# A change to a kernel

A Trainium2 kernel in raw Bass. Each change is traced through the code before it is run; then its result is given, and at the end why.

## The inputs

From the reference program:

~~~python
D_MODEL = 1024
BATCH = 1
SEQ = 256
DEPTH = 2
BLOCK = 128
HEAD_DIM = 64
N_HEADS_FOX = 16
N_HEADS_DIL = 16
WIDTH_FOX = N_HEADS_FOX * HEAD_DIM
WIDTH_DIL = N_HEADS_DIL * HEAD_DIM
DIL_PATTERNS = ((128, 1), (512, 4), (2048, 16))
N_HEADS_RET = 4
RET_QK_DIM = 256
RET_V_DIM = 512
RET_CHUNK = 128
ROT_BASE = 10000.0
EPS = 1e-6
NEG = -1e30
N_EVEN = (DEPTH + 1) // 2
N_ODD = DEPTH // 2
EVEN_IN = 4 * WIDTH_FOX + N_HEADS_FOX + 4 * WIDTH_DIL
EVEN_MIX = WIDTH_FOX + WIDTH_DIL
ODD_IN = 2 * N_HEADS_RET * RET_QK_DIM + 2 * N_HEADS_RET * RET_V_DIM
ODD_MIX = N_HEADS_RET * RET_V_DIM
f32 = jnp.float32
N_HEADS = 8
N_KV = 2
HPG = N_HEADS // N_KV
ATTN_W = N_HEADS * HEAD_DIM
KV_W = N_KV * HEAD_DIM
CONV_CH = D_MODEL - ATTN_W
CONV_W = 3
D_MIX = ATTN_W + CONV_CH
CMP_BLOCK = 32
CMP_STRIDE = 16
CMP_HIDDEN = 256
SEL_BLOCK = 64
SEL_TOPN = 16
WINDOW = 512
WIN_QBLOCK = 128
SEL_QCHUNK = 64
D_FF = 2816
N_EXPERTS = 8
TOP_K = 2
D_FF_EXPERT = 1408
N_DENSE = (DEPTH + 1) // 2
def setup_inputs(seed=0):
    out = dict(first_inputs(seed))
    for name, value in second_inputs(seed + 1).items():
        if name != "x":
            out[name + "_2"] = value
    return out
def setup_inputs(seed=0):
    import zlib
    import numpy as np
    out = dict(_drawn_inputs(seed))
    spreads = {}
    factors = {'even_norm': 4.29, 'cmp_pos_2': 4.638, 'cmp_b1_2': 8.0, 'cmp_b2_2': 8.0, 'odd_norm': 8.0}
    for name, (base, spread) in spreads.items():
        noise = np.random.default_rng([zlib.crc32(name.encode()), seed]).standard_normal(out[name].shape)
        drawn = base * np.exp(spread * noise) if base else spread * noise
        out[name] = jnp.asarray(drawn.astype(out[name].dtype))
    for name, factor in factors.items():
        out[name] = (out[name] * factor).astype(out[name].dtype)
    return out
~~~

## The kernel

This version passes the check below. Parts that the changes do not touch are left out, as marked.

~~~python
from contextlib import ExitStack
import numpy as np
import concourse.bass as bass
from concourse import mybir
P = 128
S = 256
NT = S // P
D = 1024
KD = D // P
SLOT = 2048
RING = 3
HD = 64
AHEAD = 3
HF = 16
RH, RQK, RV = 4, 256, 512
NH, NKV = 8, 2
NCMP = 15
CB, CS = 32, 16
DEPTH = 2
FT = 22
NE = 8
# ... lines 22 to 39 left out
MOE = 143
# ... lines 41 to 53 left out
N_EXTRA = O_SIN + S
# ... lines 55 to 95 left out
class Ticks:
    def __init__(self, eng, sem):
        self.eng, self.sem, self.n = eng, sem, 0
    def __call__(self, ins):
        ins.then_inc(self.sem, 1)
        self.n += 1
    def sync(self):
        self.eng.wait_ge(self.sem, self.n)
def build(nc, a, out):
    ctx = ExitStack()
    with ctx:
        def sb(name, shape, dt=F32):
            return ctx.enter_context(nc.sbuf_tensor(name, shape, dt))
        def sem(name):
            return ctx.enter_context(nc.semaphore(name))
        raw = [sb(f"raw{j}", [P, SLOT]) for j in range(RING)]
        w_hi = [sb(f"w_hi{j}", [P, SLOT], F32R) for j in range(RING)]
        w_lo = [sb(f"w_lo{j}", [P, SLOT], F32R) for j in range(RING)]
        x_hi, x_lo = sb("x_hi", [P, KD, S], F32R), sb("x_lo", [P, KD, S], F32R)
        y_at = nc.sbuf_base
        y_hi, y_lo = sb("y_hi", [P, FT, S], F32R), sb("y_lo", [P, FT, S], F32R)
        y_spare = [nc.alloc_sbuf_tensor_at(f"y_spare{j}", [P, FT, S], F32, offset=y_at + 4 * FT * S * j) for j in range(2)]
        x = sb("x", [P, NT, D])
# ... lines 119 to 125 stand in the diff
        stat = sb("stat", [P, 2 * AHEAD, 6])
        tiny = sb("tiny", [P, 256])
        part = sb("part", [P, 2, 512])
        extra = sb("extra", [P, N_EXTRA])
        def view(at, shape):
            n = int(np.prod(shape))
            names = " ".join("abc"[:len(shape)])
            return arena[:, at:at + n].rearrange(f"p ({names}) -> p {names}", **dict(zip("abc", shape)))
        qT, kT = view(0, (KD, S)), view(2048, (KD, S))
        v = view(4096, (NT, D))
        oT = view(6144, (KD, S))
        z = view(0, (NT, D))
        xT = view(2048, (KD, S))
        row = view(4096, (2, D))
        rq, rk = view(0, (RH, 2, S)), view(2048, (RH, 2, S))
        rv = view(4096, (NT, 2 * D))
        sq = view(0, (4, S))
        skd = view(1024, (2, NKV, S))
        sv = view(2048, (NT, 2, P))
        xc = view(2560, (2, 16, NKV * NCMP))
        soT = view(3520, (8, S))
        cu = view(5568, (4, S))
        cz = view(6592, (4, S + 2))
        small_raw = view(6144, (KD, NSMALL))
        w2 = view(7624, (2, 2, 128))
        assert 7624 + 512 <= 8192
        xc_hi, xc_lo = (t[:, 8:12, :].rearrange("p a b -> p (a b)")[:, 0:960]
                        .rearrange("p (a b c) -> p a b c", a=2, b=16) for t in (y_hi, y_lo))
        hid = extra[:, 0:120].rearrange("p (a b c) -> p a b c", a=2, b=2)
        kc2 = extra[:, 120:150]
        hid_rows = extra[0:2 * NCMP, 512:1024]
        vc2 = extra[0:NCMP, 160:288].rearrange("p (a b) -> p a b", a=2)
        gates = extra[:, 288:336].rearrange("p (a b) -> p a b", a=NT)
        c8 = part[:, 0, 0:S]
        g_ps = [ctx.enter_context(nc.psum_tensor(f"g_ps{j}", [P, 512], F32)) for j in range(3)]
        a_ps = [ctx.enter_context(nc.psum_tensor(f"a_ps{j}", [P, 512], F32)) for j in range(4)]
        o_ps = ctx.enter_context(nc.psum_tensor("o_ps", [P, 512], F32))
# ... lines 163 to 173 stand in the diff
        def gate_view(s):
            flat = prob[:, :, :].rearrange("p a b -> p (a b)")
            return flat[:, (s % 3) * 512:(s % 3 + 1) * 512]
        oyT = view(0, (16, S))
        def hidden_at(m):
            return part[:, m % 8 // 4, (m % 4) * P:(m % 4 + 1) * P]
        ident = const[:, C_ID:C_ID + P]
        raw_in = [sem(f"raw_in{j}") for j in range(RING)]
        hi_done, lo_done = sem("hi_done"), sem("lo_done")
        used = sem("used")
        g_free = [sem(f"g_free{j}") for j in range(3)]
        const_in, vec_in, small_in, x_in = sem("const_in"), sem("vec_in"), sem("small_in"), sem("x_in")
        extra_in, rows_in, w2_in, final_in = sem("extra_in"), sem("rows_in"), sem("w2_in"), sem("final_in")
        small_hi_done, small_done = sem("small_hi_done"), sem("small_done")
        act_own, dve_own, pool_own = sem("act_own"), sem("dve_own"), sem("pool_own")
        n_z, root_in, root_done = sem("n_z"), sem("root_in"), sem("root_done")
        n_tr, n_ev, n_hi, n_lo, h_done = sem("n_tr"), sem("n_ev"), sem("n_hi"), sem("n_lo"), sem("h_done")
        narrow_full = sem("narrow_full")
        f_in, f_exp, f_ln, f_log, f_cum, f_c8 = (sem("f_" + n) for n in ("in", "exp", "ln", "log", "cum", "c8"))
        sc_full, mx_done, ex_done, over_done = (sem(n) for n in ("sc_full", "mx_done", "ex_done", "over_done"))
        tr_done, pv_done, o_free = (sem(n) for n in ("tr_done", "pv_done", "o_free"))
        pt_done = [sem("pt_even"), sem("pt_odd")]
        gate_done, y_made, y_split = sem("gate_done"), sem("y_made"), sem("y_split")
        r_sc, r_dec, r_out, r_norm, r_tr, r_hi, r_lo = (
            sem("r_" + n) for n in ("sc", "dec", "out", "norm", "tr", "hi", "lo"))
        r_y, r_ev = sem("r_y"), sem("r_ev")
        z_pad, xc_made, xc_hi_done, xc_split = sem("z_pad"), sem("xc_made"), sem("xc_hi_done"), sem("xc_split")
        hid_copied, hid_turned, kv_full, kc_done, gates_done = (
            sem(n) for n in ("hid_copied", "hid_turned", "kv_full", "kc_done", "gates_done"))
# ... lines 203 to 208 stand in the diff
        g_slots = [s for a0, n in ([(0, 32), (40, 24), (91, 22)]
                                   + [(L_IN[l] + c, n) for l in range(DEPTH) for c, n in ((0, 7), (I_W1, 1), (I_W1 + 3, 1), (I_C, 4))]
                                   + [(MOE + 33 * i, 22) for i in range(PAIRS)]) for s in range(a0, a0 + n)]
        g_nth = {s: sum(1 for r in g_slots if r < s and r % 3 == s % 3) for s in g_slots}
        A_L = (16, 28)
        Y_L, Y_FFN = (8, 8 + 6 + FT), 8 + 6
# ... lines 215 to 217 left out
        oT2 = view(4096, (KD, S))
# ... lines 219 to 226 left out
        def kv_turn(l):
            s = L_IN[l] + I_W1 + 3
            return s % 3, g_nth[s]
# ... lines 230 to 247 left out
        pair_g = [sum(1 for m in range(FT) if (MOE + m) % 3 == j) for j in range(3)]
# ... lines 249 to 251 left out
        T_BANK = (o_ps, a_ps[3])
# ... lines 253 to 257 left out
        from_x, from_y = (x_hi, x_lo), (y_hi, y_lo)
        @block.sync
        def _(sp):
# ... lines 261 to 273 left out
            with sp.Fori(0, more * (33 // RING)) as i:
                for j in range(RING):
                    sp.wait_ge(lo_done, N_SLOTS - RING + j + 1 + RING * i)
                    sp.dma_start(raw[(N_SLOTS + j) % RING][:, :], a["w"][MOE + j + RING * i]).then_inc(raw_in[(N_SLOTS + j) % RING], 16)
            sp.wait_ge(h_done, 6)
# ... lines 279 to 281 left out
        def _(pool):
            own = Ticks(pool, pool_own)
            pool.dma_start(small_raw, a["small"]).then_inc(small_in, 16)
            pool.dma_start(extra[:, :], a["extra"][0]).then_inc(extra_in, 16)
# ... lines 286 to 294 left out
            def split_x(i):
                for b in range(4):
                    pool.wait_ge(n_hi, 4 * i + b + 1)
                    pool.tensor_tensor(x_lo[:, 2 * b:2 * b + 2, :], xT[:, 2 * b:2 * b + 2, :],
                                       x_hi[:, 2 * b:2 * b + 2, :].bitcast(F32), ALU.subtract).then_inc(n_lo, 1)
            def split_y(made, count, src, at, n, turn=0):
# ... lines 301 to 303 left out
                pool.wait_ge(pool_own, own.n + FT * turn)
                pool.tensor_tensor(y_lo[:, at:at + n, :], src, y_hi[:, at:at + n, :].bitcast(F32),
                                   ALU.subtract).then_inc(y_split, 1)
# ... lines 307 to 310 left out
            def token_h(i, tiles=range(NT)):
# ... lines 312 to 318 left out
                ins.then_inc(h_done, 1)
# ... lines 320 to 326 left out
            pool.wait_ge(used, EV_OUT)
            pool.dma_start(extra[:, :], a["extra"][1]).then_inc(extra_in, 16)
# ... lines 329 to 332 left out
            for b in range(8):
                pool.wait_ge(r_hi, b + 1)
                pool.tensor_tensor(y_lo[:, 2 * b:2 * b + 2, :], oyT[:, 2 * b:2 * b + 2, :],
                                   y_hi[:, 2 * b:2 * b + 2, :].bitcast(F32), ALU.subtract).then_inc(r_lo, 1)
            pool.wait_ge(used, OD_OUT + 8)
            pool.dma_start(view(6144, (D,)), a["rows_final"]).then_inc(final_in, 16)
# ... lines 339 to 343 left out
            for l in range(DEPTH):
                pool.wait_ge(n_lo, 4 * (3 + 2 * l))
                pool.wait_ge(h_done, 1 + 2 * l)
# ... lines 347 to 349 left out
                pool.tensor_tensor(xc_lo, xc, xc_hi.bitcast(F32), ALU.subtract).then_inc(xc_split, 1)
                for j in range(2):
                    s = L_IN[l] + I_B + j
                    split_y(g_free[s % 3], g_nth[s] + 1, wide(j), 4 + 2 * j, 2)
                for g in range(NH // 2):
                    split_y(y_made, 8 + 4 * l + g + 1, narrow(g), g, 1)
                pool.wait_ge(used, L_WO[l] + 4)
                load_rows(3 + 2 * l)
                if l:
                    pool.dma_start(upto[:, :, :], a["extra"][0][:, E_CUM:E_CUM + NT * S]
# ... lines 360 to 363 left out
                if l == 0:
                    for m in range(FT):
                        s = FFN_IN + m
                        split_y(g_free[s % 3], g_nth[s] + 1, narrow(m), m, 1)
                    pool.wait_ge(used, FFN_DOWN + 11)
                    load_rows(4)
                    root()
# ... lines 371 to 376 stand in the diff
                    token_h(6, (0,))
        @block.tensor
        def _(pe):
            def parts_mm(ps, lhs, rhs, start, stop):
                (lh, ll), (rh, rl) = lhs, rhs
                pe.matmul(ps, lh, rh, start=start, stop=False, skip_group_check=True)
                pe.matmul(ps, lh, rl, start=False, stop=False, skip_group_check=True)
                return pe.matmul(ps, ll, rh, start=False, stop=stop, skip_group_check=True)
            def mm32(ps, lhs, rhs, start=True, stop=True):
                return pe.matmul(ps, lhs, rhs, start=start, stop=stop, skip_group_check=True)
            def turned(ps, src):
                return pe.transpose(ps, src, ident)
            def pick(pair, f):
                return [f(t) for t in pair]
            def weights(s, shape):
                kw = dict(zip("kc", shape))
                return pick((w_hi[s % RING], w_lo[s % RING]), lambda t: t[:, :].rearrange("p (k c) -> p k c", **kw))
            coming = []
            def rows_slot(s):
                pe.wait_ge(lo_done, s + 1)
                if g_nth[s] > 0:
                    pe.wait_ge(g_free[s % 3], g_nth[s])
                w = weights(s, (KD, S))
                for m in range(2):
                    for k in range(KD):
                        parts_come(k)
                        mm = parts_mm(g_ps[s % 3][:, m * S:(m + 1) * S],
                                      pick(w, lambda t: t[:, k, m * P:(m + 1) * P]),
                                      pick(from_x, lambda t: t[:, k, :]), k == 0, k == KD - 1)
                mm.then_inc(used, 1)
            def token_mm(s, ps, src, k0, first, last):
                w = weights(s, (KD, S))
                for t in range(NT):
                    for k in range(KD):
                        mm = parts_mm(ps[:, t * S:(t + 1) * S], pick(src, lambda u: u[:, k0 + k, t * P:(t + 1) * P]),
                                      pick(w, lambda u: u[:, k, :]), first and k == 0 and t == 0, last and k == KD - 1)
                return mm
            def token_slot(s):
                pe.wait_ge(lo_done, s + 1)
                if g_nth[s] > 0:
                    pe.wait_ge(g_free[s % 3], g_nth[s])
                token_mm(s, g_ps[s % 3], from_x, 0, True, True).then_inc(used, 1)
            def out_slot(s0, halves, n):
                s, c, h = s0 + n, n % 4, n // 4
                pe.wait_ge(lo_done, s + 1)
                token_mm(s, a_ps[c], from_y, KD * h, h == 0, h == halves - 1).then_inc(used, 1)
            def transposed_norm(i):
                for b in range(4):
                    for j in range(2):
                        for t in range(NT):
# ... lines 427 to 429 left out
                            tr = turned(a_ps[b][:, j * S + t * P:j * S + (t + 1) * P], z[:, t, k * P:(k + 1) * P])
                    tr.then_inc(n_tr, 1)
# ... lines 432 to 437 left out
            def narrow_product(at, n):
                for t in range(NT):
                    for k in range(KD):
                        parts_come(k)
                        mm = parts_mm(a_ps[0][:, t * 32:t * 32 + n], pick(from_x, lambda u: u[:, k, t * P:(t + 1) * P]),
                                      pick((small_hi, small_lo), lambda u: u[:, k, at:at + n]),
                                      k == 0 and t == 0, k == KD - 1)
                mm.then_inc(narrow_full, 1)
            def attention(jobs, a0, outs_read, between):
                def scores(i, jb):
# ... lines 448 to 452 left out
                    for t, (at, keys) in enumerate(spans(jb)):
                        for h in range(2):
                            mm = mm32(a_ps[h][:, at:at + keys], jb["q"][h][:, t * P:(t + 1) * P],
                                      jb["k"][h][:, 0:keys], stop=jb["fox"] is None)
                        if jb["fox"] is not None:
                            for h in range(2):
                                col = C_ID + 64 * h + jb["fox"] + h
                                mm = mm32(a_ps[h][:, at:at + keys],
                                          const[64 * h:64 * h + 64, col:col + 1].to_broadcast([64, P]),
                                          c8[64 * h:64 * h + 64, 0:keys], start=False)
                    mm.then_inc(sc_full, 1)
                def turn(i, jb):
                    n = a0 + i
                    pe.wait_ge(over_done, n + 1)
                    for h in range(2):
# ... lines 468 to 470 left out
                        if jb["mask"] == "cmp":
                            for t in range(NT):
                                tr = mm32(ps[0:NCMP, t * P:(t + 1) * P], pr[:, t * NCMP:(t + 1) * NCMP], over[:, h, t, :])
                        else:
                            for c in range(3):
                                tr = mm32(ps[:, c * P:(c + 1) * P], pr[:, c * P:(c + 1) * P], over[:, h, min(c, 1), :])
                        tr.then_inc(tr_done, 1)
                def values(i, jb):
# ... lines 479 to 484 left out
                    for t in range(len(jb["v"][0])):
                        for h in range(2):
                            out_ = o_ps[64 * h:64 * h + 64, t * P:S]
                            if jb["mask"] == "cmp":
                                mm = mm32(out_, jb["v"][h][0], probT[0:NCMP, h, 0:S])
                            else:
                                mm = mm32(out_, jb["v"][h][t], probT[:, h, t * S:S + t * P],
                                          jb["first"] and t == 0, jb["last"] and t == 1)
                    mm.then_inc(pv_done, 1)
# ... lines 494 to 514 left out
            for t in range(NT):
                mm = mm32(a_ps[1][0:HF, 0:S], tiny[:, 160 + HF * t:160 + HF * (t + 1)],
# ... lines 517 to 549 left out
            for s in range(OD_V + 5, OD_V + 8):
                pe.wait_ge(g_free[s % 3], g_nth[s] + 1)
            for h in range(RH):
# ... lines 553 to 556 left out
                for half in range(2):
                    mm = mm32(a_ps[0][:, S:S + P], rk[:, h, half, P:S], rq[:, h, half, P:S], half == 0, half == 1)
                mm.then_inc(r_sc, 1)
# ... lines 560 to 567 left out
                mm32(a_ps[2][:, :], sT[:, S:S + P], rv[:, 1, hv], False, True).then_inc(r_out, 1)
            def turn_outputs(b):
# ... lines 570 to 572 left out
                for j in range(2):
                    for t in range(NT):
                        k = 2 * b + j
                        tr = turned(T_BANK[b % 2][:, j * S + t * P:j * S + (t + 1) * P], rv[:, t, k * P:(k + 1) * P])
                tr.then_inc(r_tr, 1)
# ... lines 578 to 591 left out
            def feed_forward(s0):
                for m in range(FT):
                    rows_slot(s0 + m)
                for c in range(FT // 2):
# ... lines 596 to 599 left out
                    for k in range(2):
                        for t in range(NT):
                            for n in range(2):
                                mm = parts_mm(a_ps[2 * t + n][:, :],
# ... lines 604 to 606 left out
                    mm.then_inc(used, 1)
            transposed_norm(2)
            for l in range(DEPTH):
# ... lines 610 to 616 left out
                def compress(kind, h):
                    s, first = s0 + I_W1 + 2 * kind + h, s0 + I_W1
                    if kind == 0 and h == 0:
                        pe.wait_ge(xc_split, l + 1)
                        pe.wait_ge(g_free[first % 3], g_nth[first])
                    pe.wait_ge(lo_done, s + 1)
                    w = weights(s, (KD, S))
                    for k in range(KD):
                        mm = parts_mm(g_ps[first % 3][0:2 * NCMP, kind * S:(kind + 1) * S],
# ... lines 626 to 628 left out
                    mm.then_inc(used, 1)
                def turn_rows():
                    pe.wait_ge(hid_copied, l + 1)
                    for c in range(4):
                        tr = pe.transpose(g_ps[(s0 + I_W1) % 3][:, c * 32:c * 32 + 2 * NCMP],
                                          hid_rows[:, c * P:(c + 1) * P], ident[0:2 * NCMP, 0:2 * NCMP])
                    tr.then_inc(hid_turned, 1)
                def compressed():
# ... lines 637 to 639 left out
                    pe.wait_ge(g_free[first % 3], g_nth[first] + 1)
                    pe.wait_ge(g_free[j], nth)
                    for m in range(2):
                        mm32(g_ps[j][:, 0:30], w2[:, 0, m, :], hid[:, 0, m, :], m == 0, m == 1)
                    for g in range(NKV):
                        for m in range(2):
                            mm = mm32(g_ps[j][0:NCMP, 128 + g * HD:128 + (g + 1) * HD], hid[:, 1, m, g * NCMP:(g + 1) * NCMP],
                                      w2[:, 1, m, 0:HD], m == 0, m == 1)
                    mm.then_inc(kv_full, 1)
# ... lines 649 to 658 left out
                for s in range(s0 + 1, s0 + 4):
                    pe.wait_ge(g_free[s % 3], g_nth[s] + 1)
# ... lines 661 to 671 left out
            for k in range(KD):
                parts_come(k)
                mm = parts_mm(o_ps[0:NE, 0:S], pick((small_hi, small_lo), lambda u: u[:, k, HF + 48:HF + 48 + NE]),
                              pick(from_x, lambda u: u[:, k, :]), k == 0, k == KD - 1)
            mm.then_inc(m_logits, 1)
            pe.wait_ge(m_copied, 1)
            for t in range(NT):
                tr = pe.transpose(a_ps[0][:, 32 * t:32 * t + NE], logits[:, t * P:(t + 1) * P], ident[0:NE, 0:NE])
            tr.then_inc(narrow_full, 1)
# ... lines 681 to 683 left out
            for t in range(NT):
                for u in range(t + 1):
                    mm32(a_ps[1][:, 16 * t:16 * t + NE], upto[:, u, t * P:(t + 1) * P], on[u], u == 0, u == t)
            for u in range(NT):
                mm = mm32(a_ps[1][0:1, 32:32 + NE], upto[:, u, S - 1:S], on[u], u == 0, u == NT - 1)
            mm.then_inc(m_rank, 1)
# ... lines 690 to 707 stand in the diff
                        pe.wait_ge(m_acc, 1 + 4 * i)
                    if c >= 2:
                        pe.wait_ge(m_y, c - 1 + FT // 2 * i)
                    for m in (2 * c, 2 * c + 1):
                        j = (MOE + m) % 3
                        pe.wait_ge(g_free[j], g_nth[MOE + m] + 1 + pair_g[j] * i)
                        tr = turned(a_ps[2 + c % 2][:, (m % 2) * P:(m % 2 + 1) * P], hidden_at(m))
                    tr.then_inc(m_ytr, 1)
                for m in range(FT):
# ... lines 717 to 722 stand in the diff
                                      pick(w, lambda u: u[:, k, :]), k == 0, k == KD - 1)
                    mm.then_inc(used, 1)
                    if m % 2 and m >= 3:
                        turn_hidden((m - 3) // 2)
                for c in range(FT // 2):
                    s = MOE + FT + c
                    pe.wait_ge(lo_done, s + 1 + 33 * i)
                    pe.wait_ge(m_y, c + 1 + FT // 2 * i)
                    w = weights(s, (2, D))
# ... lines 732 to 738 stand in the diff
                        turn_hidden(FT // 2 - 1)
# ... lines 740 to 746 stand in the diff
                        gather(q, o_ps)
                pe.wait_ge(m_back, 1 + i)
                pe.wait_ge(m_osb, 4 + 4 * i)
# ... lines 750 to 757 stand in the diff
                experts(i, False)
            experts(before, True)
        @block.scalar
        def _(act):
            own = Ticks(act, act_own)
            def split_hi(s, turn, slot):
# ... lines 764 to 766 left out
                if s >= RING:
                    act.wait_ge(used, slot - RING + 1)
                act.activation(w_hi[s % RING][:, :], raw[s % RING][:, :], ACT.Copy).then_inc(hi_done, 1)
            def ahead(s, turn=0):
                split_hi(s + RING, turn, s + RING * (1 + turn))
            def copy_slot(s, dst):
                act.wait_ge(used, s + 1)
                src = g_ps[s % 3][:, :].rearrange("p (a b) -> p a b", a=2)
                act.activation(dst, src, ACT.Copy).then_inc(g_free[s % 3], 1)
                ahead(s)
            def hi_x(i):
                for b in range(4):
                    act.wait_ge(n_ev, 4 * i + b + 1)
                    act.activation(x_hi[:, 2 * b:2 * b + 2, :], xT[:, 2 * b:2 * b + 2, :], ACT.Copy).then_inc(n_hi, 1)
            def attention(jobs, a0, between):
                def exps(i, h):
                    n, slot = 2 * (a0 + i) + h, 2 * ((a0 + i) % AHEAD) + h
                    act.wait_ge(mx_done, n + 1)
                    for t, (at, keys) in enumerate(spans(jobs[i])):
                        pr = prob[:, slot, at:at + keys]
                        ins = act.activation(pr, pr, ACT.Exp, bias=stat[:, slot, t:t + 1], scale=-1.0,
                                             accum_out=stat[:, slot, 2 + t:3 + t])
                    ins.then_inc(ex_done, 1)
                def copy_odd(i):
# ... lines 791 to 795 left out
                    act.activation(probT[0:p, 1, 0:w], a_ps[3][0:p, 0:w], ACT.Copy).then_inc(pt_done[1], 1)
# ... lines 797 to 810 left out
            act.activation(small_hi[:, :, :], small_raw, ACT.Copy).then_inc(small_hi_done, 1)
            act.wait_ge(n_lo, 4)
            def even_slot(s):
                b, m = s // 12, s % 12
                act.wait_ge(used, s + 1)
                src = g_ps[s % 3][:, :].rearrange("p (a b) -> p a b", a=2)
# ... lines 817 to 823 left out
                ins.then_inc(g_free[s % 3], 1)
# ... lines 825 to 830 left out
            act.activation(tiny[:, 96:128], tiny[:, 64:96], ACT.Exp, scale=-1.0).then_inc(f_exp, 1)
# ... lines 832 to 853 left out
            def gate_slot(u):
                s = OD_G + u
                act.wait_ge(used, s + 1)
                if u >= 3:
                    act.wait_ge(r_y, u - 2)
                act.activation(gate_view(s), g_ps[s % 3][:, :], ACT.Silu).then_inc(g_free[s % 3], 1)
# ... lines 860 to 863 left out
            def copy_turned(b):
                act.wait_ge(r_tr, b + 1)
                act.activation(oyT[:, 2 * b:2 * b + 2, :], T_BANK[b % 2][:, :].rearrange("p (a b) -> p a b", a=2),
                               ACT.Copy).then_inc(r_ev, 1)
# ... lines 868 to 876 left out
            for l in range(DEPTH):
# ... lines 878 to 881 left out
                act.wait_ge(h_done, 1 + 2 * l)
# ... lines 883 to 888 left out
                act.wait_ge(used, s + 1)
# ... lines 890 to 894 left out
                ins.then_inc(g_free[s % 3], 1)
                ahead(s)
                copy_slot(s0 + 3, sv[:, :, :, :].rearrange("p t b d -> p t (b d)"))
                def between(i):
                    first = s0 + I_W1
                    for m in L_STEPS.get(i, ()):
                        if m == I_U:
                            act.wait_ge(xc_made, l + 1)
                            act.activation(xc_hi, xc, ACT.Copy).then_inc(xc_hi_done, 1)
# ... lines 904 to 907 left out
                    if i == STEP_ROWS:
                        act.wait_ge(used, first + 4)
                        act.activation(hid_rows, g_ps[first % 3][0:2 * NCMP, :], ACT.Copy).then_inc(hid_copied, 1)
                    if i == STEP_TURN:
                        act.wait_ge(hid_turned, l + 1)
                        for kind in range(2):
                            for c in range(2):
                                b1 = V_B1 + 4 * l + 2 * kind + c
                                at = (2 * kind + c) * 32
                                ins = act.activation(hid[:, kind, c, :], g_ps[first % 3][:, at:at + 30],
                                                     ACT.Gelu_apprx_tanh, bias=vec[:, b1:b1 + 1])
                        ins.then_inc(g_free[first % 3], 1)
# ... lines 920 to 923 left out
                def hidden(s, slot):
                    act.wait_ge(used, slot + 1)
                    act.activation(gate_view(s)[:, 0:S], g_ps[s % 3][:, 0:S], ACT.Silu).then_inc(gate_done, 1)
                if l == 0:
                    for m in range(FT):
                        hidden(FFN_IN + m, FFN_IN + m)
                        ahead(FFN_IN + m)
                    for s in range(FFN_DOWN, FFN_DOWN + 11):
                        ahead(s)
                else:
                    act.wait_ge(m_d, 1)
                    act.activation(tiny[:, 100:102], tiny[:, 98:100], ACT.Exp).then_inc(m_exp, 1)
                    def next_x(q, count, bank=o_ps):
# ... lines 937 to 951 stand in the diff
                            if m % 2 == 0 and m >= 4:
                                y_high((m - 4) // 2)
                            act.wait_ge(used, s + 1 + 33 * i)
                            act.activation(gate_view(s)[:, 0:P], g_ps[s % 3][:, 0:P], ACT.Silu).then_inc(gate_done, 1)
                            ahead(s, 11 * i)
                        for c in range(11):
                            if c < 2:
                                y_high(9 + c)
# ... lines 960 to 966 stand in the diff
                                q = GATHER.index(c)
                                next_x(q, 5 + q + 4 * i)
                    with act.Fori(0, before) as i:
                        experts(i, False)
                    experts(before, True)
        @block.vector
        def _(dve):
            own = Ticks(dve, dve_own)
            def split_lo(s, turn, slot):
# ... lines 976 to 978 left out
                if s >= RING:
                    dve.wait_ge(used, slot - RING + 1)
                dve.tensor_tensor(w_lo[s % RING][:, :], raw[s % RING][:, :], w_hi[s % RING][:, :].bitcast(F32),
                                  ALU.subtract).then_inc(lo_done, 1)
# ... lines 983 to 998 left out
            def rms():
# ... lines 1000 to 1003 left out
                dve.tensor_scalar(tiny[:, 224:226], tiny[:, 192:194], 1.0 / D, EPS, ALU.mult, ALU.add).then_inc(root_in, 1)
# ... lines 1005 to 1016 left out
            def layer_norm():
                moments(lambda t: [x[:, t, 0:512], x[:, t, 512:D]], LN_EPS)
                y = inverse_root()
                for t in range(NT):
                    dve.tensor_scalar(z[:, t, :], x[:, t, :], tiny[:, 192 + 2 * t:193 + 2 * t], y[:, t:t + 1],
                                      ALU.subtract, ALU.mult).then_inc(n_z, 1)
# ... lines 1023 to 1034 left out
            def add_residual(s0, halves, scale, between=None):
                for n in range(4 * halves):
                    if n >= 4 * (halves - 1):
                        c = n % 4
                        dve.wait_ge(used, s0 + n + 1)
# ... lines 1040 to 1049 left out
            def router():
# ... lines 1051 to 1057 left out
                def best(on, m):
                    r = tiny[:, 96:98]
                    chain(lambda: dve.tensor_reduce(m, lg, AX.X, ALU.max),
# ... lines 1061 to 1063 left out
                          lambda: dve.tensor_tensor(on, eq, wide(r), ALU.is_equal))
                dve.wait_ge(m_logits, 1)
                dve.tensor_copy(logits, o_ps[0:NE, 0:S]).then_inc(m_copied, 1)
# ... lines 1067 to 1071 left out
                dve.tensor_tensor(tiny[:, 98:100], mx[1], mx[0], ALU.subtract).then_inc(m_d, 1)
# ... lines 1073 to 1080 left out
                for half in range(2):
                    own(dve.tensor_tensor(ranks[:, 1, :, half * NE:(half + 1) * NE], on1, on2, ALU.add))
                dve.wait_ge(h_done, 4)
# ... lines 1084 to 1089 left out
                      lambda: dve.tensor_reduce(most, a_ps[1][0:1, 32:32 + NE], AX.X, ALU.max),
                      lambda: dve.tensor_scalar(most, most, P + 0.5, float(PAIRS), ALU.is_gt, ALU.mult))
                dve.tensor_scalar(loops[0:1, 0:1], most, float(PAIRS - 1), None, ALU.add).then_inc(m_loops, 1)
            def select(at, count):
                dve.tensor_copy(ranks_now[:, :, :, :], ranks[:, :, :, at]).then_inc(m_now, 1)
                dve.wait_ge(m_now, 1 + count)
# ... lines 1096 to 1104 stand in the diff
                    table = {"causal": const[:, C_CAUSAL:C_CAUSAL + 384], "dil": extra[:, E_DIL:E_DIL + 384],
                             "cmp": const[:, C_CMP:C_CMP + 2 * NCMP]}[jb["mask"]]
                    for h in range(2):
                        n, slot = a0 + i, 2 * ((a0 + i) % AHEAD) + h
                        if n >= AHEAD:
                            dve.wait_ge(tr_done, 2 * (n - AHEAD + 1))
                        for t, (at, keys) in enumerate(spans(jb)):
                            ins = dve.tensor_tensor_reduce(prob[:, slot, at:at + keys], a_ps[h][:, at:at + keys],
                                                           table[:, at:at + keys], -SCALE, 3e38, ALU.add, ALU.min,
                                                           stat[:, slot, t:t + 1])
                        ins.then_inc(mx_done, 1)
                def inverse_sums(i, jb):
                    m = a0 + i
                    slots = slice(2 * (m % AHEAD), 2 * (m % AHEAD) + 2)
# ... lines 1119 to 1160 left out
            dve.tensor_tensor(small_lo[:, :, :], small_raw, small_hi[:, :, :].bitcast(F32), ALU.subtract).then_inc(small_done, 1)
# ... lines 1162 to 1174 left out
            dve.tensor_tensor(lf, u_, l_, ALU.subtract).then_inc(f_log, 1)
# ... lines 1176 to 1178 left out
            def even_y(u, o):
                s = EV_G[0] + u
                dve.wait_ge(g_free[s % 3], g_nth[s] + 1)
# ... lines 1182 to 1184 left out
            def outputs_to(o):
                return lambda g: dve.tensor_copy(o[:, g, :], o_ps[:, 0:S]).then_inc(o_free, 1)
# ... lines 1187 to 1211 left out
            for s in range(OD_QK, OD_QK + 8):
# ... lines 1213 to 1216 left out
                dve.wait_ge(used, s + 1)
                own(dve.tensor_tensor(cc, ps, cos, ALU.mult))
                dve.tensor_tensor(ss, ps, sin, ALU.mult).then_inc(g_free[j], 1)
                own.sync()
                dve.wait_ge(g_free[j], g_nth[s] + 1)
# ... lines 1222 to 1231 left out
            def gate_slot(u):
                s = OD_G + u
                dve.wait_ge(r_norm, u // 2 + 1)
                dve.wait_ge(g_free[s % 3], g_nth[s] + 1)
                dst = rv[:, :, u * S:(u + 1) * S]
                dve.tensor_tensor(dst, dst, gate_view(s).rearrange("p (a b) -> p a b", a=2), ALU.mult).then_inc(r_y, 1)
            def high_part(b):
                dve.wait_ge(r_ev, b + 1)
                dve.tensor_copy(y_hi[:, 2 * b:2 * b + 2, :], oyT[:, 2 * b:2 * b + 2, :]).then_inc(r_hi, 1)
# ... lines 1241 to 1270 left out
            for l in range(DEPTH):
# ... lines 1272 to 1276 left out
                dve.wait_ge(h_done, 1 + 2 * l)
# ... lines 1278 to 1283 left out
                def blocks(s, ps):
                    dve.wait_ge(used, s + 1)
                    for kind in range(2):
                        pos = V_POS + 32 * l + 16 * kind
                        for g in range(NKV):
                            for par in range(2):
                                for half in range(2):
                                    src = ps[64 * g:64 * g + 64, kind, :].rearrange(
# ... lines 1292 to 1299 left out
                    ins.then_inc(g_free[s % 3], 1)
                    dve.wait_ge(g_free[s % 3], g_nth[s] + 1)
                    dve.tensor_scalar(tiny[:, 250:251], tiny[:, 192:193], 0.0, None, ALU.mult).then_inc(xc_made, 1)
                def gated_input(s, ps, k):
                    dve.wait_ge(used, s + 1)
                    u = s0 + I_U + k // 2
                    dve.wait_ge(g_free[u % 3], g_nth[u] + 1)
                    dve.tensor_tensor(cz[:, k:k + 2, 2:2 + S], ps, cu[:, k:k + 2, :], ALU.mult).then_inc(g_free[s % 3], 1)
                    dve.wait_ge(g_free[s % 3], g_nth[s] + 1)
                def convolved(s, ps, k):
# ... lines 1310 to 1312 left out
                    for tap in range(3):
                        for q in range(2):
                            w = vec[:, V_CONV + 12 * l + 4 * tap + k + q:V_CONV + 12 * l + 4 * tap + k + q + 1]
                            src = cz[:, k + q, tap:tap + S]
# ... lines 1317 to 1321 left out
                    dve.wait_ge(used, s + 1)
                    dve.tensor_tensor(yp, yp, ps, ALU.mult).then_inc(g_free[s % 3], 1)
                def between(i):
                    if i == STEP_KV:
# ... lines 1326 to 1329 left out
                        dve.tensor_tensor(vc2[:, :, :], g_ps[j][0:NCMP, 128:256].rearrange("p (a b) -> p a b", a=2),
                                          vec[0:NCMP, V_B2V + 64 * l:V_B2V + 64 * (l + 1)].unsqueeze(1)
                                          .to_broadcast([NCMP, 2, HD]), ALU.add).then_inc(g_free[j], 1)
# ... lines 1333 to 1342 left out
                def outputs(g):
                    if g < 4:
                        dve.tensor_copy(soT[:, g, :], o_ps[:, 0:S]).then_inc(o_free, 1)
                    else:
# ... lines 1347 to 1349 left out
                        dve.tensor_tensor(part[:, g % 2, 0:S], o_ps[:, 0:S], soT[:, g, :], ALU.add).then_inc(y_made, 1)
# ... lines 1351 to 1355 left out
                def hidden(s, u0, m, count):
# ... lines 1357 to 1359 left out
                    dve.tensor_tensor(yp, gate_view(s)[:, 0:S], g_ps[j][:, S:2 * S], ALU.mult).then_inc(g_free[j], 1)
                if l == 0:
                    for m in range(FT):
                        hidden(FFN_IN + m, Y_FFN + m, m, m + 1)
                        ahead(FFN_IN + m)
                    dve.wait_ge(h_done, 2)
# ... lines 1366 to 1368 left out
                    dve.wait_ge(used, FFN_DOWN + 11)
# ... lines 1370 to 1376 left out
                select(slice(0, 2), 0)
                before = loops_of(dve)
                def next_x(q, count, bank=o_ps):
                    dve.wait_ge(m_xhi, count)
                    dve.tensor_tensor(x_lo[:, 2 * q:2 * q + 2, :], bank[:, :].rearrange("p (a b) -> p a b", a=2),
                                      x_hi[:, 2 * q:2 * q + 2, :].bitcast(F32), ALU.subtract).then_inc(m_xlo, 1)
                for q in range(4):
                    next_x(q, q + 1, a_ps[q])
# ... lines 1385 to 1393 stand in the diff
                            y_low((m - 4) // 2)
                        dve.wait_ge(gate_done, FT + m + 1 + FT * i)
                        if m >= 8:
                            dve.wait_ge(m_ytr, (m - 8) // 2 + 1 + FT // 2 * i)
                        dve.tensor_tensor(hidden_at(m), gate_view(s)[:, 0:P], g_ps[s % 3][:, P:2 * P],
                                          ALU.mult).then_inc(g_free[s % 3], 1)
                        ahead(s, 11 * i)
                        if m == 11 and not last:
                            dve.wait_ge(m_tr, 1 + i)
                            select(bass.ds(2 * i + 2, 2), 1 + i)
                    for c in range(11):
                        if c < 2:
# ... lines 1406 to 1413 stand in the diff
                            q = GATHER.index(c)
                            next_x(q, 5 + q + 4 * i)
                    dve.wait_ge(m_sct, 1 + i)
                    dve.wait_ge(m_acc, 1 + 4 * i)
                    for t in range(NT):
                        for n in range(2):
# ... lines 1420 to 1433 left out
            dve.tensor_tensor(x[:, 1, :], x[:, 1, :], row[:, 1, :], ALU.add).then_inc(h_done, 1)
def in_slots(w):
    n = w.shape[1] // S
    return w.reshape(KD, P, n, S).transpose(2, 1, 0, 3).reshape(n, P, SLOT)
def out_slots_of(w):
    h = w.shape[0] // D
    return w.reshape(h, KD, P, 4, S).transpose(0, 3, 2, 1, 4).reshape(4 * h, P, SLOT)
def ffn_slots(wg, wu, wd):
    gu = np.stack([wg.reshape(KD, P, FT, P), wu.reshape(KD, P, FT, P)], 3)
    return np.concatenate([gu.transpose(2, 1, 0, 3, 4).reshape(FT, P, SLOT),
                           wd.reshape(FT // 2, 2, P, D).transpose(0, 2, 1, 3).reshape(FT // 2, P, SLOT)])
def lay_out(i):
# ... lines 1446 to 1475 left out
    pick = [[i[f"{n}_{c}_2"] if l is None else i[f"{n}_{c}_2"][l] for c in "gb"] for n, l in norms]
# ... lines 1477 to 1493 left out
    const, extra = shape_constants()
# ... lines 1495 to 1510 left out
~~~

## The check

Each version is built for the chip and then run in the instruction-level simulator with its race detector on. The run must end, and the outputs must be finite and agree with the reference within bounds. A version can fail by a data race, a semaphore race, a deadlock, NaN or inf, wrong values, a read of memory that it has not written, or a refusal by the build. The simulator fills memory that was never written with NaN and refuses most reads of bytes that still belong to an earlier tile. The race detector takes semaphore waits and drains, with what follows from them, as order. Queue order serves between TensorE's matmuls and transposes, except in the row-tile case below; on another engine it does not order a compute instruction's write after an earlier compute instruction's read, whatever the distance. It also counts as data races, when nothing orders them, two engines on one PSUM bank and 32-partition quadrant, reads included; two matmuls from different row tiles of one tiling mode into one bank and quadrant; and two Pool instructions in which different Q7 cores both read or both write the same 16 partitions, the cores being counted from each operand's start partition. A wait on an engine's compute instruction covers its earlier compute instructions. Most reads of SBUF or PSUM bytes last written under another tensor's name are refused, padding included.

## Change 1, to the kernel above

~~~diff
--- before.py
+++ after.py
@@ -119,7 +119,9 @@
         const = sb("const", [P, N_CONST])
         vec = sb("vec", [P, N_VEC])
         small_hi, small_lo = sb("small_hi", [P, KD, NSMALL], F32R), sb("small_lo", [P, KD, NSMALL], F32R)
+        arena_at = nc.sbuf_base
         arena = sb("arena", [P, 8192])
+        prob_at = nc.sbuf_base
         prob = sb("prob", [P, 2 * AHEAD, 384])
         over = sb("over", [P, 2, NT, P])
         probT = sb("probT", [P, 2, 384])
@@ -163,11 +165,18 @@
         zero_col = sb("zero_col", [P, 1])
         logits = extra[0:NE, 512:512 + S]
         f_acc = view(0, (NT, D))
-        o_sb = view(2048, (2, D))
         upto = view(6144, (NT, S))
-        sel = view(6656, (NT, 2, P))
-        sel_g = view(7168, (NT, 2, P))
-        back = view(7680, (2, S))
+        def rounded(name, at, shape):
+            return nc.alloc_sbuf_tensor_at(name, [P, *shape], F32R, offset=at)
+        sel = rounded("sel", arena_at + 4 * 6656, (NT, 2, P))
+        back = rounded("back", arena_at + 4 * 7680, (2, S))
+        o_hi = rounded("o_hi", arena_at + 4 * 2048, (2, D))
+        o_lo = rounded("o_lo", prob_at + 4 * 1536, (2, D))
+        t_hi, t_lo = (u.rearrange("p a b -> p (a b)")[:, FT * P:FT * P + NT * D].rearrange("p (a b) -> p a b", a=NT)
+                      for u in (y_hi[:, :, :], y_lo[:, :, :]))
+        ym_hi, ym_lo = (u.rearrange("p a b -> p (a b)")[:, 0:FT * P].rearrange("p (a b) -> p a b", a=FT)
+                        for u in (y_hi[:, :, :], y_lo[:, :, :]))
+        gate_of = extra[:, 408:410]
         ranks = extra[:, 336:400].rearrange("p (a b c) -> p a b c", a=2, b=NT)
         ranks_now = extra[:, 400:408].rearrange("p (a b c) -> p a b c", a=2, b=NT)
         loops = sb("loops", [1, 1], mybir.dt.int32)
@@ -203,6 +212,7 @@
         m_logits, m_copied = sem("m_logits"), sem("m_copied")
         m_d, m_exp, m_on, m_rank, upto_in, m_loops = (sem("m_" + n) for n in ("d", "exp", "on", "rank", "upto_in", "loops"))
         m_now, m_sel, m_x, m_xhi, m_xlo = (sem("m_" + n) for n in ("now", "sel", "x", "xhi", "xlo"))
+        m_thi, m_tlo, m_ohi = (sem("m_" + n) for n in ("thi", "tlo", "ohi"))
         m_tr, m_back, m_ytr, m_yhi, m_y, m_osb, m_sct, m_acc = (
             sem("m_" + n) for n in ("tr", "back", "ytr", "yhi", "y", "osb", "sct", "acc"))
         out_done = sem("out_done")
@@ -371,6 +381,10 @@
                     split_x(4)
                     token_h(4)
                 else:
+                    for t in range(NT):
+                        pool.wait_ge(m_thi, t + 1)
+                        pool.tensor_tensor(t_lo[:, t, :], x[:, t, :], t_hi[:, t, :].bitcast(F32),
+                                           ALU.subtract).then_inc(m_tlo, 1)
                     pool.wait_ge(h_done, 4)
                     load_rows(6)
                     root()
@@ -690,18 +704,26 @@
             def gather(q, bank):
                 for k in (0, 1):
                     for t in range(NT):
-                        mm = mm32(bank[:, k * S:(k + 1) * S], x[:, t, (2 * q + k) * P:(2 * q + k + 1) * P],
-                                  sel[:, t, :, :].rearrange("p e r -> p (e r)"), t == 0, t == NT - 1)
+                        for half, src in enumerate((t_hi, t_lo)):
+                            mm = mm32(bank[:, k * S:(k + 1) * S], src[:, t, (2 * q + k) * P:(2 * q + k + 1) * P],
+                                      sel[:, t, :, :].rearrange("p e r -> p (e r)"),
+                                      t == 0 and half == 0, t == NT - 1 and half == 1)
                 mm.then_inc(m_x, 1)
-            pe.wait_ge(m_sel, 8)
-            pe.wait_ge(h_done, 4)
+            pe.wait_ge(m_sel, 4)
+            pe.wait_ge(m_tlo, NT)
             for q in range(4):
                 gather(q, a_ps[q])
             def experts(i, last):
                 pe.wait_ge(m_xlo, 4 + 4 * i)
+                gate_bank = (MOE + 2) % 3
+                pe.wait_ge(g_free[gate_bank], g_nth[MOE + 2] + pair_g[gate_bank] * i)
                 for e in range(2):
                     for t in range(NT):
-                        tr = turned(o_ps[:, e * S + t * P:e * S + (t + 1) * P], sel_g[:, t, e, :])
+                        mm32(g_ps[gate_bank][:, S + 2 * e:S + 2 * e + 1], sel[:, t, e, :].bitcast(F32),
+                             ranks_now[:, 1, t, e:e + 1], t == 0, t == NT - 1)
+                for e in range(2):
+                    for t in range(NT):
+                        tr = turned(o_ps[:, e * S + t * P:e * S + (t + 1) * P], sel[:, t, e, :].bitcast(F32))
                 tr.then_inc(m_tr, 1)
                 def turn_hidden(c):
                     if c == 0:
@@ -717,6 +739,8 @@
                     s, e = MOE + m, m // 11
                     pe.wait_ge(lo_done, s + 1 + 33 * i)
                     pe.wait_ge(g_free[s % 3], g_nth[s] + pair_g[s % 3] * i)
+                    if m == 2:
+                        pe.wait_ge(m_back, 1 + i)
                     w = weights(s, (KD, S))
                     for k in range(KD):
                         mm = parts_mm(g_ps[s % 3][:, 0:S], pick(from_x, lambda u: u[:, k, e * P:(e + 1) * P]),
@@ -732,7 +756,7 @@
                     for k in range(2):
                         m = 2 * c + k
                         for n in range(2):
-                            mm = parts_mm(a_ps[2 * (m // 11) + n][:, :], pick(from_y, lambda u: u[:, m, 0:P]),
+                            mm = parts_mm(a_ps[2 * (m // 11) + n][:, :], (ym_hi[:, m, :], ym_lo[:, m, :]),
                                           pick(w, lambda u: u[:, k, n * 512:(n + 1) * 512]), m % 11 == 0, m % 11 == 10)
                     mm.then_inc(used, 1)
                     if c == 0:
@@ -740,7 +764,7 @@
                     if c in GATHER and not last:
                         q = GATHER.index(c)
                         if q == 0:
-                            pe.wait_ge(m_sel, 16 + 8 * i)
+                            pe.wait_ge(m_sel, 8 + 4 * i)
                             pe.wait_ge(m_back, 1 + i)
                         else:
                             pe.wait_ge(m_xlo, 4 + q + 4 * i)
@@ -750,8 +774,9 @@
                 for t in range(NT):
                     for n in range(2):
                         for e in range(2):
-                            mm = mm32(a_ps[2 * t + n][:, :], back[:, e, t * P:(t + 1) * P],
-                                      o_sb[:, e, n * 512:(n + 1) * 512], e == 0, e == 1)
+                            for half, src in enumerate((o_hi, o_lo)):
+                                mm = mm32(a_ps[2 * t + n][:, :], back[:, e, t * P:(t + 1) * P],
+                                          src[:, e, n * 512:(n + 1) * 512], e == 0 and half == 0, e == 1 and half == 1)
                 mm.then_inc(m_sct, 1)
             before = loops_of(pe)
             with pe.Fori(0, before) as i:
@@ -937,15 +962,20 @@
                         act.wait_ge(m_x, count)
                         act.activation(x_hi[:, 2 * q:2 * q + 2, :], bank[:, :].rearrange("p (a b) -> p a b", a=2),
                                        ACT.Copy).then_inc(m_xhi, 1)
+                    act.wait_ge(h_done, 4)
+                    for t in range(NT):
+                        act.activation(t_hi[:, t, :], x[:, t, :], ACT.Copy).then_inc(m_thi, 1)
                     before = loops_of(act)
                     for q in range(4):
                         next_x(q, q + 1, a_ps[q])
                     def experts(i, last):
                         act.wait_ge(m_tr, 1 + i)
+                        act.activation(gate_of, g_ps[(MOE + 2) % 3][:, S:S + 4].rearrange("p (a b) -> p a b", a=2)[:, :, 0],
+                                       ACT.Copy)
                         act.activation(back[:, :, :], o_ps[:, :].rearrange("p (a b) -> p a b", a=2), ACT.Copy).then_inc(m_back, 1)
                         def y_high(c):
                             act.wait_ge(m_ytr, c + 1 + FT // 2 * i)
-                            act.activation(y_hi[:, 2 * c:2 * c + 2, 0:P],
+                            act.activation(ym_hi[:, 2 * c:2 * c + 2, :],
                                            a_ps[2 + c % 2][:, 0:S].rearrange("p (a b) -> p a b", a=2), ACT.Copy).then_inc(m_yhi, 1)
                         for m in range(FT):
                             s = MOE + m
@@ -960,7 +990,10 @@
                             if c in (6, 10):
                                 e = c // 10
                                 act.wait_ge(used, MOE + FT + (6 if e == 0 else 11) + 33 * i)
-                                act.activation(o_sb[:, e, 0:512], a_ps[2 * e][:, :], ACT.Copy).then_inc(m_osb, 1)
+                                act.wait_ge(m_back, 1 + i)
+                                for n in range(2):
+                                    act.activation(o_hi[:, e, n * 512:(n + 1) * 512], a_ps[2 * e + n][:, :], ACT.Copy,
+                                                   scale=gate_of[:, e:e + 1]).then_inc(m_ohi, 1)
                             if not (last and c >= 8):
                                 ahead(MOE + FT + c, 11 * i)
                             if c in GATHER and not last:
@@ -1096,9 +1129,8 @@
                 iota = const[:, C_IOTA:C_IOTA + P]
                 for t in range(NT):
                     for e in range(2):
-                        r, g = (ranks_now[:, c, t, e:e + 1] for c in range(2))
+                        r = ranks_now[:, 0, t, e:e + 1]
                         dve.tensor_scalar(sel[:, t, e, :], iota, r, None, ALU.is_equal).then_inc(m_sel, 1)
-                        dve.tensor_scalar(sel_g[:, t, e, :], iota, r, g, ALU.is_equal, ALU.mult).then_inc(m_sel, 1)
             def attention(jobs, a0, group_out, between):
                 def largest(i, jb):
                     dve.wait_ge(sc_full, a0 + i + 1)
@@ -1385,9 +1417,9 @@
                 def experts(i, last):
                     def y_low(c):
                         dve.wait_ge(m_yhi, c + 1 + FT // 2 * i)
-                        dve.tensor_tensor(y_lo[:, 2 * c:2 * c + 2, 0:P],
+                        dve.tensor_tensor(ym_lo[:, 2 * c:2 * c + 2, :],
                                           a_ps[2 + c % 2][:, 0:S].rearrange("p (a b) -> p a b", a=2),
-                                          y_hi[:, 2 * c:2 * c + 2, 0:P].bitcast(F32), ALU.subtract).then_inc(m_y, 1)
+                                          ym_hi[:, 2 * c:2 * c + 2, :].bitcast(F32), ALU.subtract).then_inc(m_y, 1)
                     for m in range(FT):
                         s = MOE + m
                         if m % 2 == 0 and m >= 4:
@@ -1406,8 +1438,12 @@
                             y_low(9 + c)
                         if c in (6, 10):
                             e = c // 10
-                            dve.wait_ge(used, MOE + FT + (6 if e == 0 else 11) + 33 * i)
-                            dve.tensor_copy(o_sb[:, e, 512:D], a_ps[2 * e + 1][:, :]).then_inc(m_osb, 1)
+                            for n in range(2):
+                                cols = slice(n * 512, (n + 1) * 512)
+                                dve.wait_ge(m_ohi, 2 * e + n + 1 + 4 * i)
+                                dve.scalar_tensor_tensor(o_lo[:, e, cols], a_ps[2 * e + n][:, :], gate_of[:, e:e + 1],
+                                                         o_hi[:, e, cols].bitcast(F32), ALU.mult,
+                                                         ALU.subtract).then_inc(m_osb, 1)
                         if not (last and c >= 8):
                             ahead(MOE + FT + c, 11 * i)
                         if c in GATHER and not last:
~~~

### Trace

1. Hunks, in order.
- H1: records `arena_at` and `prob_at` from `nc.sbuf_base`.
- H2: `sel`, `back`, `o_hi`, `o_lo` become F32R tensors at fixed offsets. `sel_g` and `o_sb` go. `t_hi/t_lo` and `ym_hi/ym_lo` are views of `y_hi/y_lo`. `gate_of` is `extra[:, 408:410]`.
- H3: semaphores `m_thi`, `m_tlo`, `m_ohi`.
- H4: Pool writes `t_lo`.
- H5: `gather` uses `t_hi`, `t_lo`; `m_sel` wait 4; `m_tlo` replaces `h_done`; gate matmuls go into a `g_ps` bank; the transposes read `sel`.
- H6: PE waits `m_back` at m == 2.
- H7: the down product reads `ym`.
- H8: `m_sel` wait becomes 8 + 4i.
- H9: the scatter takes `o_hi` and `o_lo`.
- H10: ACT writes `t_hi`, `gate_of`, `ym_hi`.
- H11: ACT writes both halves of `o_hi`, scaled.
- H12: `select` makes four `sel` writes.
- H13: DVE `y_low` writes `ym_lo`.
- H14: DVE writes `o_lo`, with all `m_osb` increments.

2. Space and overlap. In arena floats, `o_hi` is 2048..4096, `upto` 6144..6656, `sel` 6656..7168, `back` 7680..8192, and `f_acc` 0..2048. These are disjoint, and `row` is 4096..6144. `prob` holds 2·3·384 = 2304 floats, `over` 512 and `probT` 768, together 3584. `o_lo` starts at 1536 and has 2048, so it ends at 3584, exactly where `stat` begins. `gate_view` reaches (2 + 1)·512 = 1536. No overlap with the live gate buffer.

3. Could `nc.sbuf_base` lie below the real start of `arena`, through alignment? `small_lo` precedes it. Its columns reach HF + 48 + NE = 72 if `NSMALL` is 72, giving 8·72·4 = 2304 bytes, a multiple of 32. `arena` is 32768 bytes, and `prob`, `over` and `probT` are 9216, 2048 and 3072 bytes. The value of `NSMALL` is in left-out lines. Even a small shift would be harmless only for disjoint neighbours, but nothing printed shows one.

4. Views in y. `ym` covers 0..22·128 = 2816 and `t` covers 2816..4864, below FT·S = 5632. Old users: `from_y` in layer 1 reads rows 0..7 (0..2048), and `xc_hi/xc_lo` occupy 2048..3008. Is `t_hi` written over unread `xc` bytes? ACT first does `act.wait_ge(h_done, 4)`, and h_done 4 follows the layer's output slots: Pool waits `used, L_WO[l] + 4` before the last rows, so all PE reads are behind it. The exact `token_h` call is in left-out lines; the counts 1, 2, 3, 4 fit one increment per norm.

5. Does Pool block itself? It now waits `m_thi` before `h_done, 4`. `m_thi` needs ACT past h_done 4. Layer 0 must deliver 2 from the common part and 3 from `token_h(4)`; layer 1's common part delivers 4, before the `else` branch. ACT has also to pass `m_d`, which DVE increments before it waits for `m_exp`. No link of that chain waits for `t_lo`. PE's rank matmuls come before its `m_tlo` wait. No cycle.

6. `x` is read by ACT and Pool, and later changed by DVE's final steps. DVE waits `m_sct`, PE waited `m_tlo, NT`, Pool waited `m_thi`. The reads are ordered before that write.

7. `m_sel`: the first `select` gives 4, and the one at m == 11 of trip i gives 4 more. The first wait is 4; trip 0's wait is 8, trip 1's 12, matching 8 + 4i. Overwriting `sel` and `ranks_now` waits `m_tr, 1 + i`. The gate matmuls and both kinds of reads stand before `tr.then_inc(m_tr, 1)` on PE, whose matmuls complete in program order. PE's read of `ranks_now` follows DVE's write, because DVE waits `m_now` before incrementing `m_sel`.

8. Gate bank. (143 + 2) % 3 = 1. m = 0 uses bank 2, m = 1 bank 0, m = 2 bank 1, so the first product into bank 1 is m = 2. The wait is `g_nth[145] + pair_g[1] * i`, the one m = 2 itself makes; bank 1 serves m = 2, 5, ..., 20, seven per trip. At trip 1 all seven readers have freed it: DVE's multiply follows ACT's Silu through `gate_done`. Columns 256 and 258 are written. For e = 1, `start` clears the bank's bits but not column 256's data, whose group has ended (the Trainium skill's PSUM page: bits only are cleared). The groups are sequential, so neither loses a sum.

9. Could m = 2 overwrite or collide with ACT's `gate_of` read? m = 2 writes columns 0..255 of the same bank, but only after `pe.wait_ge(m_back, 1 + i)`. ACT's gate copy precedes the `back` copy, and a wait on that covers it. DVE does not touch bank 1 in between. ACT needs only `m_tr`, so the new wait does not deadlock. The read takes `[:, :, 0]`, columns 256 and 258; the unwritten 257 and 259 are skipped.

10. `gate_of` as a scalar. ACT reads its own result after `act.wait_ge(m_back, 1 + i)`, which closes the same-engine read-after-write. DVE reads it after `m_ohi`. Rewriting in trip i + 1 waits `m_tr` 2 + i; PE got there after `m_osb, 4 + 4 * i`, which follows DVE's and ACT's reads. Does 408..410 hold something live? `ranks_now` ends at 408 and `hid_rows`/`logits` start at 512. The router's temporaries are in left-out lines, and apart from the whole-tensor loads of `extra` no printed use touches it.

11. Output split. e = 0 waits `used` for c = 0..5, which ends at m = 10 in banks `a_ps[0..1]`; meanwhile PE writes banks 2 and 3. ACT takes bank 2e then 2e + 1, and DVE takes each after `m_ohi` 2e + n + 1 + 4i. DVE on `a_ps[0]` beside ACT on `a_ps[1]` means different banks. `m_ohi` reaches 4 per trip and `m_osb` 4 per trip, agreeing with PE's `4 + 4 * i`. The removed DVE `used` wait is implied by ACT's. Scatter over all four banks comes after `m_osb`, so both readers are done.

12. Can DVE's wait at c = 6 starve PE? ACT needs slots through c = 5. DVE's `ahead` at c = 2 prepared c = 5, and earlier gather steps need only `next_x` calls at smaller c, or for q == 0 the `m_sel` and `m_back` counts, reached before the down slots. `used` reaches its value; no cycle.

13. Rewriting `o_hi`, `o_lo`, `back`, `ym`: each writer is behind a PE signal (`used`, `m_ohi` after it, `m_tr`, `m_ytr`) issued after the previous scatter and down products. All are ordered. `t_hi/t_lo` are never rewritten during the loop.

14. Legality. `scalar_tensor_tensor` has one PSUM tensor, one SBUF tensor and an SBUF scalar, all starting at partition 0. ACT takes a [128, 1] scale. `gather` and the scatter pair F32R with F32R; the gate product and transposes pair F32 with F32 by `bitcast`. Each new name is written under that name before its first read, and `ym`/`t` keep the names `y_hi`/`y_lo`.

15. Values. `back` is now a pure 0/1 transpose, and row r of expert e is scaled by the sum over tokens of sel·gate, which is that token's gate. Since an output row serves one token, scaling before the scatter equals scaling inside it. Empty rows get gate 0 and finite products. `x` as hi plus lo through a one-hot keeps nearly full precision. `o_lo` is acc·gate − `o_hi`, which corrects whatever rounding `o_hi` took.

16. Forecast: no fault shows. The riskiest new access is the gate sum parked in `g_ps[1]`, closed by the PE wait on `m_back` at m == 2 together with the `g_free` wait before it. What remains open is the unseen use of `extra[:, 408:410]` and the base offsets. The version is expected to pass.

Verdict before the run: it passes the check (chance of passing: 83 in 100).

### Result

The version passed the check. It also gave the right result on a Trainium2 chip.

## Why change 1 passed

A near version failed with a data race:

~~~text
PsumBankConflict: PSUM bank conflict (core 0): PE WRITE(g_ps1) and the earlier Activation READ(g_ps1) both use PSUM bank 1, partitions 0-31, and nothing orders them: the earlier instruction is Activation instruction #501 and engine PE is only synchronized with Activation instructions through #500.
Prior Instruction I-11568 : ACT Activation wait:S[m_tr]>=R[Activation_tmp_11565] out=[dt.float32@extra_set+408:[[2048, 128], [1, 2]]] in=[dt.float32@g_ps1_set+256:[[512, 128], [2, 2]], 0, 1, 0] func=ActivationFunctionType.Copy 
[cut]
~~~

From that version to this one:

~~~diff
--- before.py
+++ after.py
@@ -740,4 +740,6 @@
                     pe.wait_ge(lo_done, s + 1 + 33 * i)
                     pe.wait_ge(g_free[s % 3], g_nth[s] + pair_g[s % 3] * i)
+                    if m == 2:
+                        pe.wait_ge(m_back, 1 + i)
                     w = weights(s, (KD, S))
                     for k in range(KD):
~~~

The gate sums share a bank with an expert product. PE writes them to columns 256 and 258 of `g_ps[(MOE + 2) % 3]`, with 145 % 3 = 1. ACT copies them to `gate_of`, and the product for m = 2 then writes columns 0 to 255 of that bank. Its `g_free` wait uses the same value that PE already passed before the gate matmuls, so it says nothing about ACT's new read.

The line that protects the read is `pe.wait_ge(m_back, 1 + i)` under `if m == 2`. ACT's `gate_of` copy comes before the `back` copy that increments `m_back`, and by the check's stated rule a wait on an engine's compute instruction covers its earlier compute instructions.

The near version lacked exactly those two lines. Its message names ACT's read at `g_ps1_set+256`, step 2, count 2, into `extra_set+408`. It says PE was synchronized only through Activation #500, while the read is #501. The PE instruction is not printed; the m = 2 product is the likely one. The later printed `m_back` waits come only in the down phase.

Different columns do not help. The message and the Trainium skill's PSUM page both work by bank and 32-partition quadrant. That page measured such overlaps on trn2 as errors with wrong reads. The near version on a chip: not run.

The trace in hindsight. The forecast was right. Step 9, with the bank and `g_free` count from step 8, decided it: it named ACT's gate read against the m = 2 write and the `m_back` wait that orders them. The recount agrees: bank 1 serves m = 2, 5, ..., 20, seven per trip; `m_sel`, `m_ohi` and `m_osb` each gain 4 per trip; `o_lo` ends at 3584. 

Steps 3, 4, 5, 10 and 12 rested partly on left-out lines: `NSMALL` and the base offsets, the `h_done` and `m_exp` order, other users of `extra[:, 408:410]`, and `GATHER`. The passing run shows no failure from any of these.

To carry over. When a small result is parked in spare columns of a PSUM bank that a later matmul reuses, check that the matmul waits for the new reader, since a bank-free wait already met before the parking does not cover it.
